# A change to a kernel

A Trainium2 kernel in Tile for eight cores. Each change is traced through the code before it is run; then its result is given, and at the end why.

## The inputs

From the reference program:

~~~python
D_MODEL = 2048
BATCH = 1
SEQ = 1024
DEPTH = 1
ATT_HEAD_DIM = D_MODEL // 16
ATT_HEADS = 8
ATT_KV_HEADS = 2
ATT_WIDTH = ATT_HEADS * ATT_HEAD_DIM
ATT_KV_WIDTH = ATT_KV_HEADS * ATT_HEAD_DIM
WINDOW = 128
ATT_BLOCK = 128
ROPE_THETA = 10000.0
M_HEADS = 4
M_V_DIM = D_MODEL // 8
M_QK_DIM = M_V_DIM // 2
M_WIDTH = M_HEADS * M_V_DIM
M_QK_WIDTH = M_HEADS * M_QK_DIM
M_CHUNK = 64
MIX_WIDTH = ATT_WIDTH + M_WIDTH
IN_SIZES = (ATT_WIDTH, ATT_KV_WIDTH, ATT_KV_WIDTH, M_QK_WIDTH, M_QK_WIDTH, M_WIDTH, M_WIDTH, 4 * M_HEADS)
IN_WIDTH = ATT_WIDTH + 2 * ATT_KV_WIDTH + 2 * M_QK_WIDTH + 2 * M_WIDTH + 4 * M_HEADS
N_EXPERTS = 16
EXPERT_FF = D_MODEL // 2
CAPACITY_FACTOR = 2
EPS = 1e-6
kernel_name = "hymba_style_swa_mlstm_ec_moe_encoder"
_drawn_inputs = setup_float32
def setup_float32(seed: int = 0) -> dict:
    key = jax.random.key(0)
    ks = jax.random.split(key, 16)
    f32 = jnp.float32
    nrm = lambda k, shape, scale: jax.random.normal(k, shape, f32) * scale
    f_bias = jnp.linspace(3.0, 6.0, M_HEADS, dtype=f32)
    gate_noise = nrm(ks[5], (DEPTH, 4, M_HEADS), 0.1)
    b_gates = gate_noise + jnp.stack([jnp.zeros((M_HEADS,), f32), jnp.zeros((M_HEADS,), f32), f_bias, f_bias])[None]
    return {
        "x": nrm(ks[0], (BATCH, SEQ, D_MODEL), 1.0),
        "c": nrm(ks[1], (BATCH, D_MODEL), 1.0),
        "w_ada": nrm(ks[2], (DEPTH, D_MODEL, 6 * D_MODEL), 0.5 * D_MODEL ** -0.5),
        "b_ada": nrm(ks[3], (DEPTH, 6 * D_MODEL), 0.01),
        "w_in": nrm(ks[4], (DEPTH, D_MODEL, IN_WIDTH), D_MODEL ** -0.5),
        "b_gates": b_gates,
        "q_gain": 1.0 + nrm(ks[6], (DEPTH, ATT_HEAD_DIM), 0.1),
        "k_gain": 1.0 + nrm(ks[7], (DEPTH, ATT_HEAD_DIM), 0.1),
        "sink": nrm(ks[8], (DEPTH, ATT_HEADS), 1.0),
        "m_gain": 1.0 + nrm(ks[9], (DEPTH, M_WIDTH), 0.1),
        "w_out": nrm(ks[10], (DEPTH, MIX_WIDTH, D_MODEL), MIX_WIDTH ** -0.5),
        "w_router": nrm(ks[11], (DEPTH, D_MODEL, N_EXPERTS), D_MODEL ** -0.5),
        "w_gate": nrm(ks[12], (DEPTH, N_EXPERTS, D_MODEL, EXPERT_FF), D_MODEL ** -0.5),
        "w_up": nrm(ks[13], (DEPTH, N_EXPERTS, D_MODEL, EXPERT_FF), D_MODEL ** -0.5),
        "w_down": nrm(ks[14], (DEPTH, N_EXPERTS, EXPERT_FF, D_MODEL), EXPERT_FF ** -0.5),
    }
def setup_float32(seed=0):
    import zlib
    import numpy as np
    out = dict(_drawn_inputs(seed))
    spreads = {}
    factors = {'b_ada': 5.603, 'q_gain': 8.0, 'k_gain': 8.0, 'sink': 8.0, 'm_gain': 4.556}
    for name, (base, spread) in spreads.items():
        noise = np.random.default_rng([zlib.crc32(name.encode()), seed]).standard_normal(out[name].shape)
        drawn = base * np.exp(spread * noise) if base else spread * noise
        out[name] = __import__('jax').numpy.asarray(drawn.astype(out[name].dtype))
    for name, factor in factors.items():
        out[name] = (out[name] * factor).astype(out[name].dtype)
    return out
def setup_inputs():
    return {k: jnp.asarray(v).astype(jnp.bfloat16) for k, v in setup_float32(0).items()}
~~~

## The kernel

This version passes the check below. Parts that the changes do not touch are left out, as marked.

~~~python
import numpy as np
import ml_dtypes
import concourse.bass as bass
from concourse import mybir
from concourse.libnrt import TRN2_NUM_CORES_PER_NODE, PhysicalAddress, logical_to_physical_core_id
from concourse.kernels.custom_comms.mesh import tile_mesh_einops_device
F32 = mybir.dt.float32
BF = mybir.dt.bfloat16
AF = mybir.ActivationFunctionType
OP = mybir.AluOpType
AX = mybir.AxisListType
ALL = ("core_a", "core_b", "hbm")
GROUPS = [list(range(8))]
EPS = 1e-6
QS = 128.0 ** -0.5
NEG = -1.0e30
def input_shard_spec():
    return {
        "x": (None, ALL, None),
        "w_gate": (None, ALL, None, None),
        "w_up": (None, ALL, None, None),
        "w_down": (None, ALL, None, None),
    }
def _consts():
    i = np.arange(128)
    inv = 1.0 / (10000.0 ** (np.arange(0, 128, 2, dtype=np.float32) / np.float32(128)))
    ang = np.arange(1024, dtype=np.float32)[:, None] * inv[None, :].astype(np.float32)
    cos = np.cos(ang).astype(np.float32).reshape(8, 128, 64).transpose(1, 0, 2)
    sin = np.sin(ang).astype(np.float32).reshape(8, 128, 64).transpose(1, 0, 2)
    cs = np.stack([cos, sin], 1)
    mask = np.zeros((128, 3, 128), np.float32)
    mask[:, 0] = np.where(i[None, :] >= i[:, None], 0.0, NEG)
    mask[:, 2] = np.where(i[None, :] <= i[:, None], 0.0, NEG)
    f32 = np.zeros((128, 5, 128), np.float32)
    f32[:, 0] = np.eye(128)
    f32[:, 1] = (i[:, None] <= i[None, :])
    f32[:, 2] = (i[:, None] >= i[None, :])
    f32[:, 3] = 1.0
    f32[:, 4] = (i[:, None] < i[None, :])
    idb = np.zeros((128, 2, 128), np.float32)
    idb[:, 0] = np.eye(128)
    idb[:, 1] = 1.0
    iota = i[:, None].astype(np.float32)
    return cs, mask, f32, np.arange(1024, dtype=np.float32), idb.astype(ml_dtypes.bfloat16), iota
def kernel(tc, ins, outs):
    nc = tc.nc
    V, S, G, PE, SP = nc.vector, nc.scalar, nc.gpsimd, nc.tensor, nc.sync
    pid = nc.partition_id()
    cs_d, mask_d, f32_d, tok_d, idb_d, iota_d = [
        nc.inline_tensor(np.ascontiguousarray(a), name=n)
        for a, n in zip(_consts(), ("c_rope", "c_mask", "c_f32", "c_tok", "c_idb", "c_iota"))
    ]
    x_d = ins["x"]
    w_ada = ins["w_ada"][0]
    b_ada = ins["b_ada"]
    w_in = ins["w_in"][0]
    w_out = ins["w_out"][0]
    def coll(out, in_, pat, kind, stream):
        tile_mesh_einops_device(tc, out, in_, replica_groups=GROUPS, stream=stream, **{kind: pat})
    def pair_exchange(out, src, stream):
        with tc.collective(replica_groups=GROUPS, shared_outs=[out], sems=1, stream=stream) as cc:
            for arm in tc.SwitchCoreId([mybir.EngineType.Pool], n=TRN2_NUM_CORES_PER_NODE):
                z = arm.logical % 2
                moves = []
                for peer in range(2):
                    phys = logical_to_physical_core_id(arm.logical - z + peer, arm.node_id_4 & 1, trn_type="TRN2")
                    pa = PhysicalAddress.from_phys(phys)
                    moves.append(bass.RemoteDMATransfer(
                        dma_engine_mask=0xFF << (8 * peer), srcs=[src],
                        dsts=[bass.Dst(out[:, z, :], rid=pa.rid, pnc=pa.pnc, write_sem=cc.sems[0].sem)],
                        alu_op=bass.HOSTGEN_ALU_COPY))
                cc.remote_dma_fused(moves)
            cc.wait_inc(cc.sems[0], 16, acquire=[out])
    h2all_d = nc.dram_tensor("h2all", [1024, 2048], BF)
    nb_d = nc.dram_tensor("nbrows", [2048], F32)
    modsend_d = nc.dram_tensor("modsend", [1024], BF)
    modall_d = nc.dram_tensor("modall", [8 * 1024], BF)
    with (
        tc.sbuf_pool(name="const", bufs=1) as cp,
        tc.sbuf_pool(name="big", bufs=1) as big,
    ):
        KB = 1024
        def bt(shape, dt, off, name):
            return big.tile(shape, dt, offset=off, name=name)
        idb = cp.tile([128, 2, 128], BF, name="idb")
        ident, onesb = idb[:, 0, :], idb[:, 1, :]
        cf = cp.tile([128, 5, 128], F32, name="cf")
        iota = cp.tile([128, 1], F32, name="iota")
        mhalf = cp.tile([128, 4], F32, name="mhalf")
        V.memset(mhalf[:], -0.5)
        one1 = cp.tile([1, 1], F32, name="one1")
        V.memset(one1[:], 1.0)
        modT = cp.tile([128, 8, 4], F32, name="modT")
        O0, O1, O2, O3, O4 = 0, 32 * KB, 64 * KB, 96 * KB, 128 * KB
        xT = bt([128, 8, 16, 128], BF, O2, "xT")
        wo = {}
        wl = bt([128, 16, 512], BF, O3, "wl")
        wkv = bt([128, 16, 512], BF, 48 * KB, "wkv")
        payp = tc.sbuf_pool(name="payp", bufs=1, side="right")
        paypool = payp.__enter__()
        payload = paypool.tile([128, 8, 258], BF, name="payload", tag="payload")
        cbc = tc.sbuf_pool(name="cb", bufs=1, side="right")
        cbp = cbc.__enter__()
        cg = cbp.tile([128, 8, 128], BF, name="cg")
        sg = cbp.tile([128, 8, 128], BF, name="sg")
        sink = cp.tile([128, 1], F32, name="sink")
        wr = cp.tile([128, 16, 16], BF, name="wr")
        ca32 = cp.tile([128, 16], F32, name="ca32")
        wgt = cbp.tile([128, 16, 16], BF, name="wgt")
        ca = cp.tile([128, 16], BF, name="ca")
        ppc = tc.psum_pool(name="pbp", bufs=1)
        pp = ppc.__enter__()
        def ps_mm():
            return pp.tile([128, 512], F32, tag="mm", name="mm", bufs=2)
        def ps_tr():
            return pp.tile([128, 1024], BF, tag="tr", name="tr", bufs=1)
        def ps_st(dt=F32):
            return pp.tile([128, 1024 if dt == F32 else 2048], dt, tag="st", name="st", bufs=1)
        def ps_pv():
            return pp.tile([128, 512], F32, tag="pv", name="pv", bufs=2)
        def after(dma, ev):
            tc.add_manual_dep(dma.ins, ev.ins.name,
                              mybir.DependencyInfo(mybir.DependencyClass.Sync, mybir.DependencyReason.DATA),
                              reason="prefetch pacing")
        def rstd(out, ssum, n):
            G.tensor_scalar(out, ssum, 1.0 / n, EPS, OP.mult, OP.add)
            G.tensor_tensor(out, out, mhalf[:, 0:out.shape[-1]], OP.pow)
        def ada(t, ps, h0=0, nh=2):
            for k in range(16):
                PE.matmul(ps, lhsT=ca[:, k:k + 1], rhs=t[:, k, h0:h0 + nh].rearrange("p c n -> p (c n)"),
                          start=(k == 0), stop=(k == 15))
        mh = pid // 2
        kvh = pid // 4
        wv = w_in.rearrange("(k p) c -> p k c", p=128)
        ada_v = w_ada.rearrange("(p k) (c n) -> p k c n", k=16, c=6)
        adat = [bt([128, 16, 2, 256], BF, 0, "ada0")]
        man = tc.manual_schedule(engines={mybir.EngineType.PE, mybir.EngineType.Activation, mybir.EngineType.DVE, mybir.EngineType.SP})
        man.__enter__()
        bg = cbp.tile([128, 16], BF, name="bg")
        xo = cbp.tile([128, 16, 128], BF, name="xo")
        gsb = cbp.tile([128, 8, 16], F32, name="gsb")
        qks = cbp.tile([128, 1024], BF, name="qks")
        mqk = cbp.tile([128, 2, 1024], BF, name="mqk")
        rope1 = cbp.tile([128, 2, 64], F32, name="rope1")
        gk = cbp.tile([128, 128], BF, name="gk")
        mask = cbp.tile([128, 3, 128], F32, name="mask")
        sinkb = cp.tile([128, 1], BF, name="sinkb")
        mgain = cbp.tile([128, 128], BF, name="mgain")
        bav = b_ada.rearrange("o (c n) -> o c n", c=6)
        onec = onesb[0:1, 0:1]
        with tc.sbuf_pool(name="pa", bufs=1) as pa:
            x_sb = pa.tile([128, 2048], BF, name="x_sb")
            SP.dma_start(out=x_sb[:], in_=x_d[0])
            c_sb = pa.tile([128, 16], BF, name="c_sb")
            S.dma_start(out=c_sb[:], in_=ins["c"][0].rearrange("(p k) -> p k", k=16))
            SP.dma_start(out=idb[:], in_=idb_d[:])
            for h in range(2):
                SP.dma_start(out=adat[0][:, :, h, :], in_=ada_v[:, :, h, bass.ds(pid * 256, 256)])
            ba = pa.tile([1, 2, 256], BF, name="ba")
            SP.dma_start(out=ba[:], in_=bav[:, 0:2, bass.ds(pid * 256, 256)])
            e1 = pa.tile([128, 16], F32, name="e1")
            S.activation(e1[:], c_sb[:], AF.Exp, scale=-1.0)
            V.tensor_scalar_add(e1[:], e1[:], 1.0)
            V.reciprocal(e1[:], e1[:])
            V.tensor_tensor(ca32[:], c_sb[:], e1[:], OP.mult)
            V.tensor_copy(ca[:], ca32[:])
            sq = pa.tile([128, 2048], BF, name="sq")
            ss = pa.tile([128, 1], F32, name="ss")
            S.activation(sq[:], x_sb[:], AF.Square, accum_out=ss[:])
            rr = pa.tile([128, 1], F32, name="rr")
            rstd(rr[:], ss[:], 2048)
            xn = pa.tile([128, 2048], BF, name="xn")
            for h in range(2):
                V.tensor_scalar_mul(xn[:, h * 1024:(h + 1) * 1024], x_sb[:, h * 1024:(h + 1) * 1024], rr[:])
            xsend = pa.tile([128, 16, 128], BF, name="xsend")
            mps = ps_pv()
            def ada_col(j):
                for k in range(16):
                    PE.matmul(mps[:, j:j + 1], lhsT=adat[0][:, k, j // 2, (j % 2) * 128:(j % 2 + 1) * 128], rhs=ca[:, k:k + 1],
                              start=(k == 0), stop=False)
                PE.matmul(mps[:, j:j + 1], lhsT=ba[0:1, j // 2, (j % 2) * 128:(j % 2 + 1) * 128], rhs=onec, start=False, stop=True)
            def spin(n, src):
                w = ps_mm()
                for _ in range(n):
                    PE.matmul(w[:, 0:256], lhsT=ident, rhs=src, start=True, stop=True)
            tp = ps_st(BF)
            for k in range(16):
                PE.transpose(tp[:, k * 128:(k + 1) * 128], xn[:, k * 128:(k + 1) * 128], ident)
            ev_x = V.tensor_copy(xsend[:, 0:8, :], tp[:, 0:1024].rearrange("p (j t) -> p j t", j=8))
            coll(xT[:, :, 0:8, :], xsend[:, 0:8, :], "R p k t -> S p R k t", "repeat", "xa")
            for j in range(4):
                ada_col(j)
            msend = pa.tile([128, 4], F32, name="msend")
            V.tensor_copy(msend[:, 0:2], mps[:, 0:2])
            ev_ms = V.tensor_scalar_add(msend[:, 2:4], mps[:, 2:4], 1.0)
            coll(modT[:], msend[:], "R p f -> S p R f", "repeat", "m1")
            after(SP.dma_start(out=wgt[:], in_=wv[:, :, 4608:4624]), ev_ms)
            after(S.dma_start(out=wl[:, :, 0:128], in_=wv[:, :, bass.ds(1536 + (pid % 2) * 512 + mh * 128, 128)]), ev_ms)
            ev_b = S.copy(xsend[:, 8:16, :], tp[:, 1024:2048].rearrange("p (j t) -> p j t", j=8))
            after(ev_b, ev_ms)
            coll(xT[:, :, 8:16, :], xsend[:, 8:16, :], "R p k t -> S p R k t", "repeat", "xb")
            def mod(k):
                return modT[:, k // 2, 2 + k % 2:3 + k % 2], modT[:, k // 2, k % 2:k % 2 + 1]
            for k in range(16):
                sc_, sh_ = mod(k)
                (G if k % 3 == 1 else V).tensor_scalar(xo[:, k, :], xsend[:, k, :], sc_, sh_, OP.mult, OP.add)
            after(SP.dma_start(out=cf[:], in_=f32_d[:]), ev_b)
            SP.dma_start(out=bg[:], in_=ins["b_gates"][0].rearrange("a b -> (a b)").partition_broadcast(128))
            rope = pa.tile([128, 2, 8, 64], F32, name="rope")
            gq = pa.tile([128, 128], BF, name="gq")
            def mod_x(ks):
                for k in ks:
                    sc_, sh_ = mod(k)
                    if k % 8 in (2, 5):
                        S.activation(xT[:, :, k, :], xT[:, :, k, :], AF.Identity, bias=sh_, scale=sc_)
                    else:
                        V.tensor_scalar(xT[:, :, k, :], xT[:, :, k, :], sc_, sh_, OP.mult, OP.add)
            gp = ps_pv()
            for k in range(16):
                PE.matmul(gp[:, 0:16], lhsT=xo[:, k, :], rhs=wgt[:, k, :], start=(k == 0), stop=(k == 15))
            mod_x(range(0, 3))
            gown = pa.tile([128, 16], F32, name="gown")
            ev_g = V.tensor_copy(gown[:], gp[:, 0:16])
            coll(gsb[:], gown[:], "R p f -> S p R f", "repeat", "gates")
            for q in range(2):
                d = SP.dma_start(out=wkv[:, q * 8:(q + 1) * 8, :], in_=wv[:, q * 8:(q + 1) * 8, 1024:1536])
                if q == 0:
                    after(d, ev_g)
            SP.dma_start(out=rope1[:], in_=cs_d[:, :, bass.ds(pid, 1), :].rearrange("p z o f -> p z (o f)"))
            SP.dma_start(out=gk[:], in_=ins["k_gain"][0].partition_broadcast(128))
            for o, s0 in ((128, 2560), (256, 0), (384, 3584)):
                SP.dma_start(out=wl[:, :, o:o + 128], in_=wv[:, :, bass.ds(s0 + pid * 128, 128)])
            SP.dma_start(out=gq[:], in_=ins["q_gain"][0].partition_broadcast(128))
            SP.dma_start(out=rope[:], in_=cs_d[:])
            mod_x(range(3, 8))
            mod_x(range(8, 16))
            def gate_chain():
                V.tensor_tensor(gsb[:], gsb[:], bg[:].rearrange("p (o f) -> p o f", o=1).to_broadcast([128, 8, 16]), OP.add)
                gt = cbp.tile([128, 4, 8], F32, name="gt")
                V.tensor_copy(gt[:], gsb[:].rearrange("p b (g m) -> p g b m", m=4)[:, :, :, bass.ds(pid // 2, 1)]
                              .rearrange("p g b o -> p g (b o)"))
                fz = gt[:, 2:4, :].rearrange("p g b -> p (g b)")
                ab = cbp.tile([128, 16], F32, name="ab")
                S.activation(ab[:], fz, AF.Abs)
                S.activation(ab[:], ab[:], AF.Exp, scale=-1.0)
                S.activation(ab[:], ab[:], AF.Ln, bias=1.0)
                lf = cbp.tile([128, 16], F32, name="lf")
                V.scalar_tensor_tensor(lf[:], fz, 0.0, ab[:], OP.min, OP.subtract)
                pre = cbp.tile([128, 16], F32, name="pre")
                V.memset(pre[:], 0.0)
                zer = cbp.tile([128, 8], F32, name="zer")
                V.memset(zer[:], 0.0)
                V.tensor_tensor_scan(pre[:, 1:8], lf[:, 0:7], zer[:, 0:7], 0.0, OP.add, OP.add)
                V.tensor_tensor_scan(pre[:, 14:7:-1], lf[:, 15:8:-1], zer[:, 0:7], 0.0, OP.add, OP.add)
                yield
                Fp = ps_pv()
                PE.matmul(Fp[:, 0:8], lhsT=cf[:, 1, :], rhs=lf[:, 0:8], start=True, stop=False)
                PE.matmul(Fp[:, 0:8], lhsT=cf[:, 3, :], rhs=pre[:, 0:8], start=False, stop=True)
                PE.matmul(Fp[:, 8:16], lhsT=cf[:, 2, :], rhs=lf[:, 8:16], start=True, stop=False)
                PE.matmul(Fp[:, 8:16], lhsT=cf[:, 3, :], rhs=pre[:, 8:16], start=False, stop=True)
                Fs = cbp.tile([128, 2, 8], F32, name="Fs")
                V.tensor_copy(Fs[:], Fp[:, 0:16].rearrange("p (d b) -> p d b", d=2))
                A = cbp.tile([128, 64], F32, name="A")
# ... lines 264 to 269 left out
                AT = cbp.tile([64, 128], F32, name="AT")
                V.tensor_copy(AT[:], atp[0:64, 0:128])
                R1 = cbp.tile([64, 128], F32, name="R1")
# ... lines 273 to 275 left out
                bm = cbp.tile([64, 1], F32, name="bm")
# ... lines 277 to 281 left out
                bmr = cbp.tile([1, 64], F32, name="bmr")
                V.tensor_copy(bmr[:], bmp[0:1, 0:64])
                px = cbp.tile([1, 64], F32, name="px")
# ... lines 285 to 290 left out
                pxc = cbp.tile([64, 1], F32, name="pxc")
                V.tensor_copy(pxc[:], pxp[0:64, 0:1])
                MR = cbp.tile([64, 128], F32, name="MR")
# ... lines 294 to 297 left out
                thr = cbp.tile([128, 2, 8], F32, name="thr")
# ... lines 299 to 301 left out
                NB = bt([128, 2, 8, 128], F32, 0, "NB")
# ... lines 303 to 319 left out
            kvs = cbp.tile([128, 4, 128], BF, name="kvs")
            kvr = bt([128, 8, 4, 128], BF, 8 * KB, "kvr")
            kvq = {}
            def kv_mm():
                kvq["ps"] = pp.tile([128, 512], F32, tag="gv", name="kvp", bufs=1)
                for k in range(16):
                    PE.matmul(kvq["ps"][:], lhsT=xo[:, k, :], rhs=wkv[:, k, :], start=(k == 0), stop=(k == 15))
                    if k in (5, 11):
                        next(chain)
                ck = pa.tile([128, 2, 128], F32, name="ck")
                for h in range(2):
                    V.tensor_tensor(ck[:, 0, h * 64:(h + 1) * 64], rope1[:, 0], gk[:, h * 64:(h + 1) * 64], OP.mult)
                V.scalar_tensor_tensor(ck[:, 1, 0:64], rope1[:, 1], -1.0, gk[:, 64:128], OP.mult, OP.mult)
                V.tensor_tensor(ck[:, 1, 64:128], rope1[:, 1], gk[:, 0:64], OP.mult)
                kvq["ck"] = ck
            def kv_post():
                kvp, ck = kvq["ps"], kvq["ck"]
                ss2 = pa.tile([128, 2], F32, name="ss2k")
                kr = pa.tile([128, 2, 128], F32, name="kr")
                ktok = pa.tile([128, 2, 128], BF, name="ktok")
# ... lines 340 to 350 left out
            def kv_tail():
                tr = ps_tr()
                for z in range(2):
                    PE.transpose(tr[:, z * 128:(z + 1) * 128], kvq["ktok"][:, z, :], ident)
                V.tensor_copy(kvs[:, 0:2, :], tr[:, 0:256].rearrange("p (z t) -> p z t", z=2))
                coll(kvr[:], kvs[:], "R p z f -> S p R z f", "repeat", "kv")
            next(chain)
            kv_mm()
# ... lines 359 to 365 left out
            for _ in chain:
                pass
            SP.dma_start(out=mgain[:], in_=ins["m_gain"][0, bass.ds(pid * 128, 128)].partition_broadcast(128))
            SP.dma_start(out=sinkb[:], in_=ins["sink"][0, bass.ds(pid, 1)].partition_broadcast(128))
            SP.dma_start(out=iota[:], in_=iota_d[:])
            SP.dma_start(out=wr[:], in_=ins["w_router"][0].rearrange("(k p) e -> p k e", p=128))
            SP.dma_start(out=mask[:], in_=mask_d[:])
            NB, A, thr = res["NB"], res["A"], res["thr"]
            gf = pa.tile([128, 2, 128], F32, name="gf")
# ... lines 375 to 382 left out
        def pass2(b, ps, k0, k1):
            for k in range(k0, k1):
                PE.matmul(ps[:, 0:384], lhsT=xT[:, b, k, :], rhs=wl[:, k, 128:512], start=(k == 0), stop=(k == 15))
# ... lines 386 to 389 left out
        def load_w(view, off, name, nk, nf, evs=()):
            if off is None:
                t = s4p.tile([128, nk, nf], BF, name=name, tag=name)
            else:
                t = bt([128, nk, nf], BF, off, name)
            for q in range(4):
                d = SP.dma_start(out=t[:, q * nk // 4:(q + 1) * nk // 4, :], in_=view[:, q * nk // 4:(q + 1) * nk // 4, :])
                if q < len(evs):
                    after(d, evs[q])
            return t
        with (
            tc.sbuf_pool(name="pb", bufs=1) as pb,
            tc.sbuf_pool(name="pb2", bufs=2) as pb2,
        ):
            adat.append(bt([128, 16, 2, 256], BF, O3 + 16 * KB, "ada1"))
            adat.append(bt([128, 16, 2, 256], BF, 48 * KB, "ada2"))
            kvl = pb.tile([128, 8, 2, 128], BF, name="kvl")
            mv = pb.tile([128, 8, 132], BF, name="mv")
            G.memset(mv[:], 1.0)
            W = pb.tile([128, 8, 9, 128], BF, name="W")
            sig = pb.tile([128, 8, 128], BF, name="sig")
            V.tensor_copy(sink[:], sinkb[:])
            mgh = pb.tile([128, 128], F32, name="mgh")
            V.tensor_scalar_mul(mgh[:], mgain[:], 0.5)
            qT = pb.tile([128, 1024], BF, name="qT")
            ssq = pb.tile([128, 8], F32, name="ssq")
            pre_chunks = []
            for c2 in (2, 1):
                for h in range(2):
                    pre_chunks.append((adat[c2][:, :, h, :], ada_v[:, :, c2 * 2 + h, bass.ds(pid * 256, 256)]))
            wg0 = bt([128, 16, 1024], BF, O2, "wg0")
            for c in (2, 3, 4, 5):
                pre_chunks.append((c, wov[:, c * 2:c * 2 + 2, :]))
            for q in range(2):
                pre_chunks.append((wg0[:, q * 4:(q + 1) * 4, :], wg_v[0][:, q * 4:(q + 1) * 4, :]))
            for c in (6, 7, 0, 1):
                pre_chunks.append((c, wov[:, c * 2:c * 2 + 2, :]))
            def prefetch(ev, n=1):
                for _ in range(n):
                    if pre_chunks:
                        o_, i_ = pre_chunks.pop(0)
                        if isinstance(o_, int):
                            wo[o_] = bt([128, 2, 2048], BF, o_ * 8 * KB, f"wo{o_}")
                            o_ = wo[o_][:]
                        after(SP.dma_start(out=o_, in_=i_), ev)
            br = pb.tile([1, 1024], BF, name="br")
            SP.dma_start(out=br[:].rearrange("o (c n) -> o c n", c=4), in_=bav[:, 2:6, bass.ds(pid * 256, 256)])
            gvb = {}
            def gemv(c2):
                if not gvb:
                    gvb[0] = pp.tile([128, 512], F32, tag="gv", name="gv", bufs=1)
                for j in range(4):
                    o = gvb[0][:, (c2 - 1) * 4 + j:(c2 - 1) * 4 + j + 1]
                    for k in range(16):
                        PE.matmul(o, lhsT=adat[c2][:, k, j // 2, (j % 2) * 128:(j % 2 + 1) * 128], rhs=ca[:, k:k + 1],
                                  start=(k == 0), stop=False)
                    f = (c2 - 1) * 512 + j * 128
                    PE.matmul(o, lhsT=br[0:1, f:f + 128], rhs=onec, start=False, stop=True)
            def gemv_out():
                mc = pb.tile([128, 8], F32, name="mc")
                V.tensor_copy(mc[:], gvb[0][:, 0:8])
                mt = pp.tile([128, 512], F32, tag="gv", name="mt", bufs=1)
                PE.transpose(mt[0:8, 0:128], mc[:], cf[:, 0, :])
                mr = pb.tile([8, 128], BF, name="mr")
                S.copy(mr[:], mt[0:8, 0:128])
                SP.dma_start(out=modsend_d[:].rearrange("(j n) -> j n", j=8), in_=mr[:])
            def mlstm_d(j):
                D = pb2.tile([128, 9, 128], BF, name="D")
                if j > 0:
                    S.activation(D[:, 0:j, :], NB[:, 1, 0:j, :], AF.Exp, bias=A[:, 32 + j:33 + j], scale=-1.0)
                S.activation(D[:, j:8, :], NB[:, 0, j:8, :], AF.Exp, bias=A[:, j:j + 1], scale=-1.0)
                S.activation(D[:, 8, :], NB[:, 1, j, :], AF.Exp, bias=A[:, 32 + j:33 + j], scale=-1.0)
                G.affine_select(D[:, j, :], D[:, j, :], pattern=[[1, 128]], compare_op=OP.is_ge, fill=0.0, base=0,
                                channel_multiplier=-1)
                G.affine_select(D[:, 8, :], D[:, 8, :], pattern=[[-1, 128]], compare_op=OP.is_ge, fill=0.0, base=0,
                                channel_multiplier=1)
                return D
            def mlstm_st(j):
                st = ps_st()
                for h in range(2):
                    PE.matmul(st[:, h * 512:(h + 1) * 512], lhsT=mqk[:, 1, j * 128:(j + 1) * 128],
                              rhs=mqk[:, 0, h * 512:(h + 1) * 512], start=True, stop=True)
                return st
            def mlstm_w(j, st, D):
                V.scalar_tensor_tensor(W[:, j, 0:8, :], st[:].rearrange("p (b t) -> p b t", b=8), QS, D[:, 0:8, :], OP.mult, OP.mult)
                V.scalar_tensor_tensor(W[:, j, 8, :], st[:, j * 128:(j + 1) * 128], QS, D[:, 8, :], OP.mult, OP.mult)
            def post2(b, ps):
                ss1 = pb2.tile([128, 1], F32, name="ss1")
                junk = pb2.tile([128, 128], BF, name="junk")
                S.activation(junk[:], ps[:, 128:256], AF.Square, accum_out=ss1[:])
                S.copy(mv[:, b, 0:128], ps[:, 0:128])
                th = pb2.tile([128, 128], F32, name="th")
                ev = S.activation(th[:], ps[:, 256:384], AF.Tanh, scale=0.5)
                rstd(ss1[:], ss1[:], 128)
                return lambda: post2b(b, ps, ss1, th, ev)
            def post2b(b, ps, ss1, th, ev):
                r1 = pb2.tile([128, 128], F32, name="r1")
                r2 = pb2.tile([128, 128], F32, name="r2")
                rk = pb2.tile([128, 128], BF, name="rk")
                V.scalar_tensor_tensor(r1[:], ps[:, 128:256], ss1[:], cg[:, b, :], OP.mult, OP.mult)
                V.scalar_tensor_tensor(r2[:, 0:64], ps[:, 192:256], ss1[:], sg[:, b, 0:64], OP.mult, OP.mult)
                V.scalar_tensor_tensor(r2[:, 64:128], ps[:, 128:192], ss1[:], sg[:, b, 64:128], OP.mult, OP.mult)
                G.tensor_tensor(rk[:], r1[:], r2[:], OP.add)
                V.scalar_tensor_tensor(sig[:, b, :], th[:], 1.0, mgh[:], OP.add, OP.mult)
                return rk, ev
            def q_tr(b, rk):
                tr = ps_tr()
                PE.transpose(tr[:, 0:128], rk[:], ident)
                V.tensor_copy(qT[:, b * 128:(b + 1) * 128], tr[:, 0:128])
            def span(n):
                lo, hi = max(n - 1, 0), min(n + 1, 7)
                return lo, hi - lo + 1
            def att_a1(n):
                lo, nk = span(n)
                L = nk * 128
                mo_ = lo - (n - 1)
                sp = ps_pv()
                for q in range(nk):
                    PE.matmul(sp[:, q * 128:(q + 1) * 128], lhsT=qT[:, n * 128:(n + 1) * 128], rhs=kvl[:, lo + q, 0, :],
                              start=True, stop=True)
                return sp
            def att_a2(n, sp):
                lo, nk = span(n)
                L = nk * 128
                mo_ = lo - (n - 1)
                sm = pb2.tile([128, 384], F32, name="sm")
                mx = pb2.tile([128, 1], F32, name="mx")
# ... lines 517 to 519 left out
                P = pb2.tile([128, 384], BF, name="P")
                rs = pb2.tile([128, 2], F32, name="rs")
                def acts():
                    S.activation(P[:, 0:L], sm[:, 0:L], AF.Exp, bias=mx[:], accum_out=rs[:, 0:1])
                    S.activation(rs[:, 1:2], sink[:], AF.Exp, bias=mx[:])
                def fin():
                    ri = pb2.tile([128, 1], F32, name="ri")
                    V.tensor_tensor(ri[:], rs[:, 0:1], rs[:, 1:2], OP.add)
                    V.reciprocal(ri[:], ri[:])
                    V.tensor_scalar_mul(P[:, 0:L], P[:, 0:L], ri[:])
                    return P
                return acts, fin
            def att_b(n, P):
                lo, nk = span(n)
                L = nk * 128
                tr = ps_tr()
                for q in range(nk):
                    PE.transpose(tr[:, q * 128:(q + 1) * 128], P[:, q * 128:(q + 1) * 128], ident)
                PT = pb2.tile([128, 384], BF, name="PT")
                V.tensor_copy(PT[:, 0:L], tr[:, 0:L])
                return PT
            def att_c(n, PT):
                lo, nk = span(n)
                po = ps_pv()
                for q in range(nk):
                    PE.matmul(po[:, 0:128], lhsT=kvl[:, lo + q, 1, :], rhs=PT[:, q * 128:(q + 1) * 128],
                              start=(q == 0), stop=(q == nk - 1))
                return S.copy(payload[:, n, 0:128], po[:, 0:128])
            def o1(p):
# ... lines 549 to 561 left out
                dns = [pb2.tile([128, 2], F32, name=f"dn{p % 2}") for _ in ii]
# ... lines 563 to 568 left out
                h1s = [pb2.tile([128, 128], F32, name=f"h1{p % 2}") for _ in ii]
# ... lines 570 to 572 left out
            def o2(p):
                pvs, dns, h1s = osts[p]
                hms = [pb2.tile([128, 128], F32, name="r2" if p % 2 else "r1") for _ in range(2)]
# ... lines 576 to 578 left out
                for z in range(2):
                    i = 2 * p + z
                    junk2 = pb2.tile([128, 128], BF, name="junk")
                    S.activation(junk2[:], hms[z][:], AF.Square, accum_out=ssq[:, i:i + 1])
                    hg = pb2.tile([128, 128], BF, name=f"hg{p % 2}")
                    G.tensor_tensor(hg[:], hms[z][:], sig[:, i, :], OP.mult)
                    hgs[p].append(hg)
            def o3(p):
                tr = ps_tr()
                for z in range(2):
                    PE.transpose(tr[:, z * 128:(z + 1) * 128], hgs[p][z][:], ident)
                return V.tensor_copy(payload[:, 2 * p:2 * p + 2, 128:256], tr[:, 0:256].rearrange("p (z t) -> p z t", z=2))
            rks, Ps, PTs, hgs, sts, Ds, sps, pss, osts, obank = {}, {}, {}, {}, {}, {}, {}, {}, {}, {}
            def in_(n):
                return 0 <= n < 8
            for it in range(0, 12):
# ... lines 595 to 634 left out
                if it == 9:
                    gemv_out()
                    coll(modall_d[:], modsend_d[:], "R c -> S (R c)", "repeat", "m2")
                    modb = bt([128, 3, 8, 256], BF, O3 + 16 * KB, "modb")
                    x_sb = bt([128, 2048], BF, O3 + 28 * KB, "x_sb2")
# ... lines 640 to 662 left out
        s4p = s4c.__enter__()
        with (
            tc.sbuf_pool(name="pd", bufs=1) as pd,
            tc.psum_pool(name="pdp", bufs=1) as pp,
        ):
            def bank(dt=F32):
                return pp.tile([128, 512 if dt == F32 else 1024], dt, tag="bk", name="bk", bufs=4)
            selT = pd.tile([128, 2, 1024], BF, name="selT")
            gate = pd.tile([128, 2], F32, name="gate")
            idx = pd.tile([128, 2], mybir.dt.uint32, name="idx")
            g2 = pd.tile([128, 256], BF, name="g2")
            SP.dma_start(out=g2[:], in_=modsend_d[768:1024].partition_broadcast(128))
            mix = pd.tile([128, 8, 258], BF, name="mix", tag="C4")
            coll(mix[:], payload[:], "R p S f -> S p R f", "rearrange", "mix")
            mb = modb[:].rearrange("p c r n -> p c (r n)")
            sc2 = pd.tile([128, 2048], BF, name="sc2", tag="B4")
            V.tensor_scalar_add(sc2[:], mb[:, 2, :], 1.0)
            h2T = pd.tile([128, 16, 128], BF, name="h2T", tag="A4")
            def to_T(src, n):
                tp = bank(BF)
                for j in range(4):
                    k = n * 4 + j
                    PE.transpose(tp[:, j * 128:(j + 1) * 128], src[:, k * 128:(k + 1) * 128], ident)
                S.copy(h2T[:, n * 4:(n + 1) * 4, :], tp[:, 0:512].rearrange("p (j t) -> p j t", j=4))
            def route(ps, n):
                for k in range(n * 4, n * 4 + 4):
                    PE.matmul(ps, lhsT=h2T[:, k, :], rhs=wr[:, k, :], start=(k == 0), stop=(k == 15))
            def spin(n):
                for _ in range(n):
                    PE.matmul(warm[:], lhsT=ident, rhs=x_sb[:, 0:512], start=True, stop=True)
            warm = bank()
            lg_ps = pp.tile([128, 1024], F32, tag="rk", name="lg", bufs=2)
            c0_ps = pp.tile([128, 1024], F32, tag="rk", name="c0", bufs=2)
            spin(8)
            sq4 = pd.tile([128, 4], F32, name="sq4")
            sqm = pd.tile([128, 16], F32, name="sqm")
            ev_mix = V.tensor_copy(sqm[:].rearrange("p (s f) -> p s f", f=2), mix[:, :, 256:258])
            V.tensor_reduce(sq4[:], sqm[:].rearrange("p (m g) -> p m g", m=4), AX.X, OP.add)
            rstd(sq4[:], sq4[:], 256)
            for q in (2, 3):
                d = SP.dma_start(out=wg0[:, q * 4:q * 4 + 4, :], in_=wg_v[0][:, q * 4:q * 4 + 4, :])
                if q == 2:
                    after(d, ev_mix)
            wu0 = load_w(wu_v[0], None, "wu0", 16, 1024)
            dg = pd.tile([128, 4, 128], F32, name="dg", tag="equ0")
            for m in range(4):
                V.tensor_scalar_mul(dg[:, m, :], cf[:, 0, :], sq4[:, m:m + 1])
            ms = pd.tile([128, 8, 128], BF, name="ms", tag="equ1")
            ssd = pd.tile([128, 4], F32, name="ssd")
            junk = pd.tile([128, 512], BF, name="junkd", tag="ob", bufs=2)
            x1 = pd.tile([128, 2048], F32, name="x1", tag="x1")
            u = bt([128, 2048], BF, O3 + 8 * KB, "u")
            for n in range(4):
                po = bank()
                for k in range(16):
                    if n == 0 and k == 8:
                        rb = bank()
                        PE.matmul(rb[:], lhsT=cf[:, 3, :], rhs=dg[:].rearrange("p m t -> p (m t)"), start=True, stop=True)
                        for m in range(4):
                            V.tensor_tensor(ms[:, 2 * m:2 * m + 2, :], mix[:, 2 * m:2 * m + 2, 128:256],
                                            rb[:, m * 128:(m + 1) * 128].rearrange("p (o t) -> p o t", o=1).to_broadcast([128, 2, 128]), OP.mult)
                    lh = mix[:, k, 0:128] if k < 8 else ms[:, k - 8, :]
                    PE.matmul(po[:], lhsT=lh, rhs=wo[k // 2][:, k % 2, n * 512:(n + 1) * 512], start=(k == 0), stop=(k == 15))
                    if n > 1 and k == 11:
                        to_T(u, n - 2)
                        if n > 2:
                            route(lg_ps[:, 0:16], n - 3)
                if n == 0:
                    for m in range(4):
                        to_T(mb[:, 1], m)
                if n == 1:
                    for m in range(4):
                        route(c0_ps[:, 0:16], m)
                    c0 = pd.tile([128, 16], F32, name="c0s")
                    V.tensor_copy(c0[:], c0_ps[:, 0:16])
                sl = slice(n * 512, (n + 1) * 512)
                tmp = pd.tile([128, 512], F32, name="tmp", bufs=2)
                V.tensor_tensor(tmp[:], po[:], mb[:, 0, sl], OP.mult)
                V.tensor_tensor(x1[:, sl], tmp[:], x_sb[:, sl], OP.add)
                V.tensor_tensor(u[:, sl], x1[:, sl], sc2[:, sl], OP.mult)
                S.activation(junk[:], x1[:, sl], AF.Square, accum_out=ssd[:, n:n + 1])
            to_T(u, 2)
            route(lg_ps[:, 0:16], 1)
            to_T(u, 3)
            for n in (2, 3):
                route(lg_ps[:, 0:16], n)
            r2 = pd.tile([128, 1], F32, name="r2d")
            V.tensor_reduce(r2[:], ssd[:], AX.X, OP.add)
            rstd(r2[:], r2[:], 2048)
            lg = pd.tile([128, 16], F32, name="lgs")
            V.scalar_tensor_tensor(lg[:], lg_ps[:, 0:16], r2[:], c0[:], OP.mult, OP.add)
            nm = pd.tile([128, 1], F32, name="nm")
            V.tensor_reduce(nm[:], lg[:], AX.X, OP.max, negate=True)
            aff = pd.tile([128, 16], F32, name="aff")
            rsum = pd.tile([128, 1], F32, name="rsum")
            S.activation(aff[:], lg[:], AF.Exp, bias=nm[:], accum_out=rsum[:])
            V.reciprocal(rsum[:], rsum[:])
            ev_a = V.tensor_scalar_mul(aff[:], aff[:], rsum[:])
            affr = pd.tile([128, 8, 2], F32, name="affr")
            coll(affr[:], aff[:].rearrange("p (s f) -> p s f", f=2), "R p S f -> S p R f", "rearrange", "aff")
            h2 = pd.tile([128, 2048], BF, name="h2", tag="h2")
            for n in range(4):
                sl = slice(n * 512, (n + 1) * 512)
                ev_h = V.scalar_tensor_tensor(h2[:, sl], u[:, sl], r2[:], mb[:, 1, sl], OP.mult, OP.add)
            coll(h2all_d[:].rearrange("(r p) d -> p r d", p=128), h2[:], "R p d -> S p R d", "repeat", "h2")
            wd0 = load_w(wd_v[0], O0, "wd0", 8, 2048, [ev_h])
            tokrow = bt([128, 1024], F32, O3 + 8 * KB, "tokrow")
            SP.dma_start(out=tokrow[:], in_=tok_d[:].partition_broadcast(128))
            x1b = bt([128, 2048], BF, O3 + 28 * KB, "x1b")
            S.copy(x1b[:], x1[:])
            arows, eqs = [], []
            for e in range(2):
                diag = pd.tile([128, 8, 128], F32, name="diag", tag="A4")
                for b in range(8):
                    ev_d = V.tensor_scalar_mul(diag[:, b, :], cf[:, 0, :], affr[:, b, e:e + 1])
                arow = bt([128, 1024], F32, O3 + e * 4 * KB, f"arow{e}")
                for h in range(2):
                    ar = bank()
                    PE.matmul(ar[:], lhsT=cf[:, 3, :], rhs=diag[:, h * 4:(h + 1) * 4, :].rearrange("p b t -> p (b t)"),
                              start=True, stop=True)
                    S.copy(arow[:, h * 512:(h + 1) * 512], ar[:])
                eq = pd.tile([128, 8, 128], F32, name="eq", tag="C4")
                for b in range(8):
                    G.tensor_scalar(eq[:, b, :], arow[:, b * 128:(b + 1) * 128], affr[:, b, e:e + 1], None, OP.is_equal)
                equ = pd.tile([128, 8, 128], BF, name=f"equ{e}", tag=f"equ{e}")
                G.tensor_tensor(equ[:], eq[:], cf[:, 4:5, :].to_broadcast([128, 8, 128]), OP.mult)
                arows.append(arow)
                eqs.append(equ)
            wg1 = load_w(wg_v[1], O1, "wg1", 16, 1024, [ev_d])
            xeT = pd.tile([128, 2, 16, 128], BF, name="xeT", tag="x1")
            xrs = []
            def rank(e):
                rk_ps = pp.tile([128, 1024], F32, tag="rk", name="rk_ps", bufs=2)
                arow = arows[e]
                for b in range(8):
                    gi = e * 8 + b
                    Gm = bt([128, 1024], BF, O3 + 12 * KB + (gi % 8) * 2 * KB, f"Gm{gi}")
                    a = affr[:, b, e:e + 1]
                    V.tensor_scalar(Gm[:, 0:(b + 1) * 128], arow[:, 0:(b + 1) * 128], a, None, OP.is_lt)
                    if b < 7:
                        V.tensor_scalar(Gm[:, (b + 1) * 128:], arow[:, (b + 1) * 128:], a, None, OP.is_le)
                    for h in range(2):
                        PE.matmul(rk_ps[:, h * 512:(h + 1) * 512], lhsT=onesb, rhs=Gm[:, h * 512:(h + 1) * 512],
                                  start=(b == 0), stop=False)
                for h in range(2):
                    PE.matmul(rk_ps[:, h * 512:(h + 1) * 512], lhsT=onesb,
                              rhs=eqs[e][:, h * 4:(h + 1) * 4, :].rearrange("p b t -> p (b t)"), start=False, stop=True)
                V.tensor_scalar(selT[:, e, :], rk_ps[:], iota[:], None, OP.is_equal)
                jk = pd.tile([128, 1024], F32, name="jk", tag="C4")
                fi = pd.tile([128, 1], F32, name=f"fi{e}")
                V.scalar_tensor_tensor(jk[:], selT[:, e, :], 1.0, tokrow[:], OP.mult, OP.mult, accum_out=fi[:])
                V.tensor_copy(idx[:, e:e + 1], fi[:])
                xr = pd.tile([128, 2048], BF, name=f"xr{e}", tag="A4" if e == 0 else "B4")
                G.indirect_dma_start(out=xr[:], out_offset=None, in_=h2all_d[:],
                                     in_offset=bass.IndirectOffsetOnAxis(ap=idx[:, e:e + 1], axis=0))
                xrs.append(xr)
            def gates(e):
                jk = pd.tile([128, 1024], F32, name="jk", tag="C4")
                V.scalar_tensor_tensor(jk[:], selT[:, e, :], 1.0, arows[e][:], OP.mult, OP.mult, accum_out=gate[:, e:e + 1])
            def xe_tr(e):
                for h in range(2):
                    tp = bank(BF)
                    for j in range(8):
                        k = h * 8 + j
                        PE.transpose(tp[:, j * 128:(j + 1) * 128], xrs[e][:, k * 128:(k + 1) * 128], ident)
                    (V.tensor_copy if h == 0 else S.copy)(xeT[:, e, h * 8:(h + 1) * 8, :], tp[:].rearrange("p (j c) -> p j c", j=8))
            hts = pd.tile([128, 2, 8, 128], BF, name="hts", tag="h2")
            def gate_up(e, wg, wu):
                gb, ub = [bank(), bank()], [bank(), bank()]
                for bk_, w in ((gb, wg), (ub, wu)):
                    for k in range(16):
                        for h in range(2):
                            PE.matmul(bk_[h][:], lhsT=xeT[:, e, k, :], rhs=w[:, k, h * 512:(h + 1) * 512], start=(k == 0), stop=(k == 15))
                hid = pd.tile([128, 1024], BF, name="hid", tag="equ0")
                for h in range(2):
                    sl_ = pd.tile([128, 512], F32, name="sl_", tag="equ1")
                    S.activation(sl_[:], gb[h][:], AF.Silu)
                    V.tensor_tensor(hid[:, h * 512:(h + 1) * 512], sl_[:], ub[h][:], OP.mult)
                for h in range(2):
                    tp = bank(BF)
                    for j in range(4):
                        PE.transpose(tp[:, j * 128:(j + 1) * 128], hid[:, (h * 4 + j) * 128:(h * 4 + j + 1) * 128], ident)
                    (V.tensor_copy if h == 0 else S.copy)(hts[:, e, h * 4:(h + 1) * 4, :], tp[:, 0:512].rearrange("p (j c) -> p j c", j=4))
            yrs = []
            def down(e, wd):
                yt = pd.tile([128, 2048], BF, name="yt", tag="A4" if e == 0 else "B4")
                for n in range(4):
                    ps = bank()
                    for k in range(8):
                        PE.matmul(ps[:], lhsT=hts[:, e, k, :], rhs=wd[:, k, n * 512:(n + 1) * 512], start=(k == 0), stop=(k == 7))
                    if n % 2 == 0:
                        S.mul(yt[:, n * 512:(n + 1) * 512], ps[:], gate[:, e:e + 1])
                    else:
                        V.tensor_scalar_mul(yt[:, n * 512:(n + 1) * 512], ps[:], gate[:, e:e + 1])
                yr = pd.tile([128, 8, 256], BF, name="yr0", tag="C4") if e == 0 else bt([128, 8, 256], BF, O0, "yr1")
                coll(yr[:], yt[:].rearrange("p (s c) -> p s c", s=8), "R p S c -> S p R c", "rearrange", f"y{e}")
                yrs.append(yr)
            rank(0)
            gates(0)
            rank(1)
            xe_tr(0)
            gates(1)
            x1s = paypool.tile([128, 8, 258], BF, name="x1s", tag="payload")[:, :, 0:256]
            coll(x1s, x1b[:].rearrange("p (s c) -> p s c", s=8), "R p S c -> S p R c", "rearrange", "x1")
            wu1 = load_w(wu_v[1], O3, "wu1", 16, 1024)
            gate_up(0, wg0, wu0)
            wd1 = load_w(wd_v[1], O2, "wd1", 8, 2048)
            selA = s4p.tile([128, 8, 2, 1024], BF, name="selA", tag="wu0")
            coll(selA[:].rearrange("p r e t -> p r (e t)"), selT[:].rearrange("p e t -> p (e t)"), "R p t -> S p R t", "repeat", "sel")
            xe_tr(1)
            down(0, wd0)
            gate_up(1, wg1, wu1)
            cbs = [pp.tile([128, 4, 256], F32, tag="rk", name=f"cb{q}", bufs=2) for q in range(2)]
            def combine(e, q):
                for z in range(2):
                    blk = q * 2 + z
                    for r in range(8):
                        PE.matmul(cbs[q // 2][:, (q % 2) * 2 + z, :], lhsT=selA[:, r, e, blk * 128:(blk + 1) * 128], rhs=yrs[e][:, r, :],
                                  start=(e == 0 and r == 0 and z == 0), stop=(e == 1 and r == 7 and z == 1))
            for q in range(4):
                combine(0, q)
            down(1, wd1)
            ov = outs[0][0].rearrange("(q z p) (r c) -> q p r z c", z=2, p=128, r=8)
            for q in range(4):
                combine(1, q)
                tmp = pd.tile([128, 512], F32, name="tmp", bufs=2)
                V.tensor_tensor(tmp[:].rearrange("p (z c) -> p z c", z=2), cbs[q // 2][:, (q % 2) * 2:(q % 2) * 2 + 2, :],
                                g2[:].rearrange("p (o c) -> p o c", o=1).to_broadcast([128, 2, 256]), OP.mult)
                ob = pd.tile([128, 512], BF, name="ob", tag="ob", bufs=2)
                V.tensor_tensor(ob[:].rearrange("p (z c) -> p z c", z=2), tmp[:].rearrange("p (z c) -> p z c", z=2),
                                x1s[:, q * 2:q * 2 + 2, :], OP.add)
                gt_ = bt([128, 8, 512], BF, O1 + q * 8 * KB, f"gt{q}")
                coll(gt_[:], ob[:], "R p f -> S p R f", "repeat", f"g{q}")
                for z in range(2):
                    SP.dma_start(out=ov[q][:, :, z, :], in_=gt_[:, :, z * 256:(z + 1) * 256])
        man.__exit__(None, None, None)
        s4c.__exit__(None, None, None)
        payp.__exit__(None, None, None)
~~~

## The check

Each version is built for the chip and then run in the instruction-level simulator with its race detector on. The run must end, and the outputs must be finite and agree with the reference within bounds. A version can fail by a data race, a semaphore race, a deadlock, NaN or inf, wrong values, a read of memory that it has not written, or a refusal by the build. The simulator fills memory that was never written with NaN and refuses most reads of bytes that still belong to an earlier tile. Tile gives a tile its slot at its first write; tiles of one tag take their slots in the order in which the code first writes them, while other ready work may be reordered; a deadlock over slots is found when the kernel is built.

## Change 1, to the kernel above

~~~diff
--- before.py
+++ after.py
@@ -2,7 +2,9 @@
 import ml_dtypes
 import concourse.bass as bass
 from concourse import mybir
-from concourse.libnrt import TRN2_NUM_CORES_PER_NODE, PhysicalAddress, logical_to_physical_core_id
+from concourse.libnrt import (
+    TRN2_NUM_CORES_PER_NODE, PhysicalAddress, get_dma_mask_from_physical, logical_to_physical_core_id,
+)
 from concourse.kernels.custom_comms.mesh import tile_mesh_einops_device
 F32 = mybir.dt.float32
 BF = mybir.dt.bfloat16
@@ -71,6 +73,16 @@
                         alu_op=bass.HOSTGEN_ALU_COPY))
                 cc.remote_dma_fused(moves)
             cc.wait_inc(cc.sems[0], 16, acquire=[out])
+    def gather0(out, src, stream):
+        with tc.collective(replica_groups=GROUPS, shared_outs=[out], sems=1, stream=stream) as cc:
+            for arm in tc.SwitchCoreId([mybir.EngineType.Pool]):
+                r = arm.logical % 8
+                phys = [logical_to_physical_core_id(arm.logical - r + p, arm.node_id_4, trn_type="TRN2") for p in range(8)]
+                masks = [get_dma_mask_from_physical(p, phys[0]) for p in phys]
+                pa = PhysicalAddress.from_phys(phys[0], node_id=arm.node_id_4)
+                cc.remote_dma(out[:, r, :], src, remote_sem=cc.sems[0], pid=pa.pnc, routing_id=pa.rid, dma_engine_mask=masks[r])
+                if r == 0:
+                    cc.wait_inc(cc.sems[0], sum(bin(m).count("1") for m in masks), acquire=[out])
     h2all_d = nc.dram_tensor("h2all", [1024, 2048], BF)
     nb_d = nc.dram_tensor("nbrows", [2048], F32)
     modsend_d = nc.dram_tensor("modsend", [1024], BF)
@@ -892,7 +904,7 @@
                 V.tensor_tensor(ob[:].rearrange("p (z c) -> p z c", z=2), tmp[:].rearrange("p (z c) -> p z c", z=2),
                                 x1s[:, q * 2:q * 2 + 2, :], OP.add)
                 gt_ = bt([128, 8, 512], BF, O1 + q * 8 * KB, f"gt{q}")
-                coll(gt_[:], ob[:], "R p f -> S p R f", "repeat", f"g{q}")
+                gather0(gt_[:], ob[:], f"g{q}")
                 for z in range(2):
                     SP.dma_start(out=ov[q][:, :, z, :], in_=gt_[:, :, z * 256:(z + 1) * 256])
         man.__exit__(None, None, None)
~~~

### Trace

1. The diff, hunk by hunk.
 - Import: adds `get_dma_mask_from_physical` beside the three existing names. No buffer.
 - New helper `gather0(out, src, stream)`: one collective with one semaphore, an arm per core on the Pool engine, one `remote_dma` per arm into `out[:, r, :]`, and a `wait_inc` only in arms with `r == 0`. It touches `cc.sems[0]`, the slot index `r` and the engine masks.
 - Call site: `coll(gt_[:], ob[:], "R p f -> S p R f", "repeat", ...)` becomes `gather0(gt_[:], ob[:], f"g{q}")` for q = 0..3. It touches `gt0`..`gt3` at `O1 + q * 8 * KB`, tag `ob` (2 bufs) and streams g0..g3. The two `SP.dma_start` lines that read `gt_` are unchanged.

2. Shapes and operands. `ob` is `[128, 512]` BF, 1024 bytes per partition. `gt_` is `[128, 8, 512]` BF, 8192 bytes per partition. `out[:, r, :]` is `[128, 512]`, matching `src`. Source and destination are both SBUF bf16, with no PSUM operand and no cast. For r = 0 the slice covers bytes 0..1023 of gt, for r = 3 bytes 3072..4095, and for r = 7 bytes 7168..8191. All lie in bounds. No tile is added and no size changes, so space is unchanged.

3. Semaphore count on core 0. The increments come from `remote_sem=cc.sems[0]` with `dma_engine_mask=masks[r]`; the wait is `sum(bin(m).count("1") for m in masks)`. Does one increment per mask bit fit what the existing helper shows? In `pair_exchange` each core sends to both peers, the mask `0xFF << (8 * peer)` has 8 bits, and each receiver gets two transfers: 8 + 8 = 16, which is the constant in `cc.wait_inc(cc.sems[0], 16, ...)`. The Trainium skill also says that each participating DMA engine posts its own +1 after its data. In `gather0` core 0 receives eight transfers, r = 0 to 7, each with popcount(masks[r]). Every arm of a group computes the same `masks` list, as `arm.logical - r + p` names cores 0..7 for every r. The sum therefore equals all increments, and the wait passes only when all eight have landed. The count closes.

4. Destination of each arm. r = 0: `phys[0]` is its own core, a self copy into `gt_[:, 0, :]`. r = 3: `arm.logical - 3 + 0` is core 0 and the slice is `[:, 3, :]`. r = 7: core 0 again, slice 7. `pid=pa.pnc, routing_id=pa.rid` always come from `phys[0]`. No arm addresses any core but core 0. The old `R p f -> S p R f` with "repeat" delivered every R to every S, so it filled all eight cores.

5. Does `SwitchCoreId` without `n` leave a core with no arm? `pair_exchange` gives `n=TRN2_NUM_CORES_PER_NODE` and masks `node_id_4 & 1`; here the default is used with the whole `node_id_4`. The printed lines do not show the default, so nothing follows from it. It stays an unknown, not a fault.

6. Can a sender overwrite `wg1` on core 0 while `gate_up(1, wg1, wu1)` still reads it? `gt_` shares the bytes of `wg1`, and the collective names `shared_outs=[out]` with all eight cores in `GROUPS`, the same declaration `pair_exchange` uses. Tile's collectives carry ready signals that peers wait for. Core 0's part in q = 0 also needs its `ob`, which follows `combine(1, 0)`; that consumes `yrs[1]`, which depends on `down(1, wd1)` and on `gate_up(1, ...)`. No unordered pair appears in the printed lines.

7. Reuse of `ob`: q = 2 takes the buffer of q = 0. The send reads `ob` inside the collective, so its release waits on that access as Tile records it. The printed lines show no separate local-completion argument; what `remote_dma` adds by itself is not visible. No finding.

8. The removed waits. The old collective delivered eight slots on every core and ordered the SP reads behind that. The new wait is inside `if r == 0:`. On cores 1 to 7 there is no `wait_inc` and no `acquire=[out]`. Does this hang? No: nothing increments those cores' semaphore and nothing waits on it, while core 0 gets all its increments. No deadlock from this.

9. Who writes the bytes that the SP reads? After `gather0` comes, on all cores with no arm or test on `pid`, `SP.dma_start(out=ov[q][:, :, z, :], in_=gt_[:, :, z * 256:(z + 1) * 256])` for z = 0, 1.
 - On core 0, q = 0: slots 0..7 are filled and the wait has acquired `out`. Good.
 - On core 1, q = 0: by step 4 no transfer names core 1 as destination, and no other line writes `gt0`. The read still takes all eight slots, 8192 bytes per partition.
 - On core 7, q = 3: the same for `gt3`.

10. What lies in those bytes on cores 1..7? `wg1 = load_w(wg_v[1], O1, "wg1", 16, 1024, [ev_d])` is 16 * 1024 * 2 = 32768 bytes at 32 KiB, thus 32..64 KiB. `gt0` is 32..40 KiB, which is k rows 0..3 of `wg1`; `gt2` is 48..56 KiB, rows 8..11; `gt3` is 56..64 KiB, rows 12..15. No line between rewrites them. The bytes therefore still belong to `wg1`, an earlier tile, when SP reads them under the name `gt_`. The check refuses such a read. If that refusal did not act, finite expert weights would be stored as the output of cores 1..7.

11. Could something excuse it? If only core 0's output were compared, the stale values on the others would not show as wrong. The printed lines do not say which core's output is taken. That escape also needs the read check to regard `gt_` as written by the collective merely because it is in `shared_outs`; the code has no local write for that.

12. Weighing. The semaphore sum, shapes and destination slices close. The unconditional SP read of `gt_` on cores 1..7 does not: no writer exists on any schedule, and the bytes are `wg1`'s. It is met at q = 0, before any comparison of values. Wrong values on seven cores ranks second, and the unseen default of `SwitchCoreId` third. The forecast is a refused stale read, with some chance that only core 0 counts and the version passes.

Verdict before the run: it reads memory that it has not written, or goes out of bounds (chance of passing: 36 in 100).

### Result

The version read memory that it had not written, or went out of bounds.

~~~text
concourse.bass_interp.WorkerFailure: Worker process crashed during simulation: 2 (exit code 1), 3 (exit code 1), 4 (exit code 1), 5 (exit code 1), 6 (exit code 1), 7 (exit code 1), 8 (exit code 1)
Worker 2 raised RuntimeError: Attempt to read data for sbuf tensor gt0_2519 (id: 319) accessed memory that's potentially conflicting with
- wg1_1982 (line 96, id: 276)
(The other workers' errors are in this exception's `raised`, and on stderr.)
~~~

## Trying a fix

Steps 9 and 10 found it: workers 2 to 8 are cores 1 to 7; the message's `gt0` lies on bytes of `wg1`, and worker 1, core 0, is absent. The stores of `gt_` must exist only where `gather0` delivers, in the core 0 arm.

~~~diff
--- before.py
+++ after.py
@@ -906,6 +906,8 @@
                 gt_ = bt([128, 8, 512], BF, O1 + q * 8 * KB, f"gt{q}")
                 gather0(gt_[:], ob[:], f"g{q}")
-                for z in range(2):
-                    SP.dma_start(out=ov[q][:, :, z, :], in_=gt_[:, :, z * 256:(z + 1) * 256])
+                for arm in tc.SwitchCoreId([mybir.EngineType.Pool]):
+                    if arm.logical % 8 == 0:
+                        for z in range(2):
+                            G.dma_start(out=ov[q][:, :, z, :], in_=gt_[:, :, z * 256:(z + 1) * 256])
         man.__exit__(None, None, None)
         s4c.__exit__(None, None, None)
~~~

Cores 1 to 7 no longer read `gt0` to `gt3`. On core 0 the stores come after the join of `gather0` and wait for its full count, so all eight slots have landed. The main risk is that the outputs of cores 1 to 7 are compared although they now stay unwritten. Smaller risks are a plain DMA inside a Pool arm and arms that hold no instruction. The first risk weighs most. Chance of passing: 62 in 100.

The patched version passed the check.

The run confirms that `gather0` delivers all eight slots on core 0 and that the check passes without stores from cores 1 to 7; the patched version was not run on a chip. The patch cures the fault: no core reads a `gt_` that it does not receive. It gives up the SP queue for these stores, which now sit in Pool arms. They could also stand inside `gather0`'s own `r == 0` arm, after its `wait_inc`, but that was not run.

## Why change 1 failed

The deciding rule, that bytes of an earlier tile may not be read, is the check's. Before the change, the "repeat" broadcast protected the stores: it pushed every slot into each core's own `gt_`, and the reads waited for that. The `wait_inc` in the `r == 0` arm gives the other cores no such cover. Where the arms join, their count is padded up to core 0's total, so their reads go ahead with nothing delivered.

By the code, a chip running the failing version would send `wg1` weights to the output from seven cores; not run.

The trace in hindsight. The forecast was right. Steps 4, 9 and 10 decided it.

Step 1 is false in "The two `SP.dma_start` lines": they stand in a loop over z, so one line runs twice per q, eight times in all. Step 8 is false where it says that on cores 1 to 7 nothing increments the semaphore and nothing waits on it: the join of the arms pads their count to core 0's total, and the reads after the join wait for that total. Its conclusion, that this causes no deadlock, holds.

The failing run settles one half of step 11: `shared_outs` alone did not make `gt_` count as written, and the read crashes a core other than 0 before any comparison. The passing run bears on the other half: the check needed no output stores from cores 1 to 7. Step 5 assumed nothing, and the patched version kept the default `SwitchCoreId` in `gather0` and passed. Step 3's sum also passed there. The 36 for passing leaned on step 11's escape, which needed both halves.

To carry over. When an all-core broadcast is replaced by a gather to one core, check that every later read of the destination is also confined to that core, since the others keep whatever tile held those bytes before.
